# A change to a kernel

A Trainium2 kernel in Tile for eight cores. Each change is traced through the code before it is run; then its result is given, and at the end why.

## The inputs

From the reference program:

~~~python
D_MODEL = 2048
BATCH = 1
SEQ = 256
DEPTH = 1
MIX_WIDTH = D_MODEL
ATTN_WIDTH = MIX_WIDTH // 2
SSM_WIDTH = MIX_WIDTH - ATTN_WIDTH
HEAD_DIM = 64
N_Q_HEADS = ATTN_WIDTH // HEAD_DIM
KV_RATIO = 8
N_KV_HEADS = N_Q_HEADS // KV_RATIO
KV_DIM = N_KV_HEADS * HEAD_DIM
WINDOW = 128
SSM_GROUP = 16
N_SSM_GROUPS = SSM_WIDTH // SSM_GROUP
STATE = 64
IN_COLS = ATTN_WIDTH + 2 * KV_DIM + SSM_WIDTH
D_FF = ((8 * D_MODEL // 3 + 255) // 256) * 256
CONV_WIDTH = 3
EPS = 1e-6
NEG = -1e30
kernel_name = "hybrid_swa_s5_convffn_sandwich_adaln"
~~~

The reference program's inputs, by name, type and shape, before any split over the cores:

~~~text
x: bfloat16 [1, 256, 2048]
c: bfloat16 [1, 2048]
w_ada: bfloat16 [1, 2048, 12288]
b_ada: bfloat16 [1, 12288]
g_pre_mix: bfloat16 [1, 2048]
g_post_mix: bfloat16 [1, 2048]
w_in: bfloat16 [1, 2048, 2304]
attn_sinks: bfloat16 [1, 16]
lam_re: bfloat16 [1, 64, 64]
lam_im: bfloat16 [1, 64, 64]
log_step: bfloat16 [1, 64]
ssm_b_re: bfloat16 [1, 64, 64, 16]
ssm_b_im: bfloat16 [1, 64, 64, 16]
ssm_c_re: bfloat16 [1, 64, 16, 64]
ssm_c_im: bfloat16 [1, 64, 16, 64]
ssm_d: bfloat16 [1, 64, 16]
w_glu: bfloat16 [1, 1024, 1024]
g_attn_out: bfloat16 [1, 1024]
g_ssm_out: bfloat16 [1, 1024]
w_out: bfloat16 [1, 2048, 2048]
g_pre_ffn: bfloat16 [1, 2048]
g_post_ffn: bfloat16 [1, 2048]
w_up: bfloat16 [1, 2048, 11264]
conv_w: bfloat16 [1, 3, 11264]
conv_b: bfloat16 [1, 11264]
w_down: bfloat16 [1, 5632, 2048]
~~~

## The kernel

This version passes the check below. Parts that the changes do not touch are left out, as marked.

~~~python
import math
from concourse import mybir
import concourse.bass as bass
BF = mybir.dt.bfloat16
F32 = mybir.dt.float32
ALU = mybir.AluOpType
ACTF = mybir.ActivationFunctionType
AX = mybir.AxisListType
M8 = ("core_a", "core_b", "hbm")
EPS = 1e-6
MAGIC = 12582912.0
TWO_PI = 6.283185
def input_shard_spec():
    return {
        "attn_sinks": (None, M8),
        "lam_re": (None, M8, None),
        "lam_im": (None, M8, None),
        "log_step": (None, M8),
        "ssm_b_re": (None, M8, None, None),
        "ssm_b_im": (None, M8, None, None),
        "ssm_c_re": (None, M8, None, None),
        "ssm_c_im": (None, M8, None, None),
# ... lines 23 to 27 left out
def kernel(tc, ins, outs):
    nc = tc.nc
    V, A, G, T, SY = nc.vector, nc.scalar, nc.gpsimd, nc.tensor, nc.sync
    pid = SY.partition_id()
    pidv = V.partition_id()
    out = outs[0]
    def dep(inst, on):
        tc.add_manual_dep(
            inst.ins, on.ins.name,
            mybir.DependencyInfo(mybir.DependencyClass.Sync, mybir.DependencyReason.DATA),
            reason="load order",
        )
# ... lines 40 to 42 left out
    ):
        def bank(name, dt=F32, shape=None):
            shape = shape or [128, 512 if dt == F32 else 1024]
            return PS.tile(shape, dt, name=name, tag="b")
        am = P.tile([128, 8, 4], F32, name="am")
        ar = P.tile([128, 8, 6], F32, name="ar")
        ag = P.tile([128, 8, 2], F32, name="ag")
        zg = P.tile([128, 8, 256], BF, name="zg")
        qs = P.tile([128, 8, 4], F32, name="qs")
        rM = [P.tile([128, 8, 256], BF, name=f"rM{i}") for i in range(2)]
        hg = P.tile([128, 8, 2, 256], BF, name="hg")
        yg = [P.tile([p_, 8, 256], BF, name=f"yg{i}") for i, p_ in enumerate((128, 64, 64))]
# ... lines 55 to 58 left out
        ) as cc:
            sem = list(cc.sems)
            def gather(dst, src, i):
                cc.remote_dma_broadcast_einops(dst, src, remote_sem=sem[i], repeat="R p f -> S p R f")
                cc.wait_inc(sem[i], 16, acquire=[dst])
            def scatter(dst, src, i):
                cc.remote_dma_broadcast_einops(dst, src, remote_sem=sem[i], rearrange="R p S f -> S p R f")
                cc.wait_inc(sem[i], 16, acquire=[dst])
            with tc.sbuf_pool(name="early", bufs=1) as E:
                vecs = E.tile([128, 128], BF, name="vecs")
                lam = E.tile([8, 3, 64], BF, name="lam")
                wam = E.tile([128, 16, 512], BF, name="wam")
                x_sb = E.tile([128, 2, 2048], BF, name="x_sb")
                wu_ = E.tile([128, 16, 128], BF, name="wu_")
                wkv = E.tile([128, 16, 256], BF, name="wkv")
                wq = E.tile([128, 16, 128], BF, name="wq")
                hT = E.tile([128, 16, 256], BF, name="hT")
                wout = E.tile([128, 2, 2048], BF, name="wout")
                wglu = E.tile([128, 8, 128], BF, name="wglu")
                war = E.tile([128, 16, 768], BF, name="war")
                xo = E.tile([32, 2048], BF, name="xo")
                cvec = E.tile([88, 2, 64], BF, name="cvec")
                wgf = P.tile([128, 16, 256], BF, name="wgf")
# ... lines 82 to 91 left out
                badav = E.tile([96, 128], BF, name="badav")
                SY.dma_start(badav[:], ins["b_ada"][0].rearrange("(k p) -> k p", p=128))
                SY.dma_start(vecs[16:32], ins["g_pre_mix"][0].rearrange("(k p) -> k p", p=128))
                dvec = E.tile([128, 1], BF, name="dvec")
                vec2 = E.tile([128, 128], BF, name="vec2")
                sinkb = E.tile([128, 2], BF, name="sinkb")
# ... lines 98 to 101 left out
                ident = P.tile([128, 128], BF, name="ident")
                G.memset(ident[:], 1.0)
                G.affine_select(ident[:], ident[:], pattern=[[-1, 128]], compare_op=ALU.is_equal, fill=0.0, base=0, channel_multiplier=1)
                braw = E.tile([128, 2, 4, 16], BF, name="braw")
                G.dma_start(braw[:, 0], ins["ssm_b_re"][0].rearrange("(gp g2) p h -> (g2 p) gp h", g2=2))
                G.dma_start(braw[:, 1], ins["ssm_b_im"][0].rearrange("(gp g2) p h -> (g2 p) gp h", g2=2))
                NB = 64
                iot = E.tile([128, NB], mybir.dt.int32, name="iot")
                G.iota(iot[:], pattern=[[1, NB]], base=0, channel_multiplier=0)
                iotf = E.tile([128, NB], F32, name="iotf")
                G.tensor_copy(iotf[:], iot[:])
                craw = E.tile([128, 2, 2, 64], BF, name="craw")
                for i, nme in enumerate(("ssm_c_re", "ssm_c_im")):
                    G.dma_start(craw[:, i, 0], ins[nme][0].rearrange("g h p -> (g h) p"))
                sel = E.tile([128, 2, 64], BF, name="sel")
                mh = P.tile([128, 1], F32, name="mh")
                V.memset(mh[:], -0.5)
                wz = P.tile([128, 512], BF, name="wz")
                V.memset(wz[:], 0.0)
                epst = P.tile([128, 1], F32, name="epst")
                V.memset(epst[:], EPS)
                dum = P.tile([128, 2], F32, name="dum")
                V.memset(dum[:], 0.5)
                eb = E.tile([128, 2, 4, 4, 2, 16], BF, name="eb")
                V.memset(eb[:], 0.0)
                ce = E.tile([128, 2, 4, 2, 16], BF, name="ce")
# ... lines 128 to 130 left out
                identf = E.tile([8, 8], F32, name="identf")
                V.tensor_copy(identf[:], ident[0:8, 0:8])
                ca = E.tile([128, 2, 4, 4, 2, 16], BF, name="ca")
                V.memset(ca[:], 0.0)
                uz = E.tile([128, 4, 4, 64], BF, name="uz")
                V.memset(uz[:], 0.0)
                kt_sb = E.tile([128, 4, 128], BF, name="kt_sb")
                V.memset(kt_sb[:], 0.0)
                on2 = E.tile([128, 2], BF, name="on2")
# ... lines 140 to 142 left out
                on1 = E.tile([128, 1], BF, name="on1")
                V.memset(on1[:], 1.0 / 1024)
                ones = E.tile([128, 128], BF, name="ones")
                V.memset(ones[:], 1.0)
                o2048 = P.tile([128, 128], BF, name="o2048")
                V.memset(o2048[:], 1.0 / 2048)
                def table(fn):
                    A.activation(dum[:, 1:2], dum[:, 0:1], fn)
                def warm(n):
                    wps_ = bank("warm")
                    for _ in range(n):
                        T.matmul(wps_[:], lhsT=ident[:], rhs=wz[:], start=True, stop=True)
                table(ACTF.Tanh)
                dt = E.tile([8, 1], F32, name="dt")
                A.activation(dt[:], lam[:, 2, 0:1], ACTF.Exp)
                lf = E.tile([8, 4, 2, 64], F32, name="lf")
# ... lines 159 to 166 left out
                lt = E.tile([128, 4, 4], F32, name="lt")
# ... lines 168 to 173 left out
                cT = E.tile([128, 16], F32, name="cT")
                V.tensor_copy(cT[:], vps[:, 0:16])
                fr = E.tile([128, 4, 4], F32, name="fr")
# ... lines 177 to 181 left out
                NA = 20 + 4 * NB
                ang = E.tile([128, 2, NA], F32, name="ang")
                rnd = E.tile([128, 2, NA], F32, name="rnd")
                pw = E.tile([128, 4, 5], F32, name="pw")
                p4 = E.tile([128, 4], F32, name="p4")
                p4r = E.tile([128, 4], F32, name="p4r")
                ssq = E.tile([128, 2], F32, name="ssq")
                xrs = E.tile([128, 2], F32, name="xrs")
                mg = E.tile([128, 4, 5], F32, name="mg")
                cth = E.tile([128, 16], F32, name="cth")
                cact = P.tile([128, 16], BF, name="cact")
# ... lines 193 to 215 left out
                bl = E.tile([128, 2, 4, 16], F32, name="bl")
                blt = E.tile([128, 2, 2, 4, 16], F32, name="blt")
# ... lines 218 to 224 left out
                dec = E.tile([128, 2, 4, 64], F32, name="dec")
# ... lines 226 to 228 left out
                xp = E.tile([128, 2, 4, 64], BF, name="xp")
                G.memset(xp[:, :, :, 0:1], 0.0)
                sc = E.tile([128, 2, NA], F32, name="sc")
                pam = bank("pam")
                def ada_mix(k0, k1):
                    for k in range(k0, k1):
                        for m in range(4):
                            T.matmul(pam[:, m:m + 1], lhsT=wam[:, k, 128 * m:128 * m + 128], rhs=cact[:, k:k + 1], start=(k == 0 and m == 0), stop=(k == 15), skip_group_check=True)
                def x_tr(n, q):
                    tp = bank("tp", BF, [128, 8, 128])
                    for k in range(8):
                        T.transpose(tp[:, k], x_sb[:, n, 128 * (8 * q + k):128 * (8 * q + k) + 128], ident[:])
                    dst = hT[:, 8 * q:8 * q + 8, 128 * n:128 * n + 128]
                    if (n, q) == (1, 0):
                        V.tensor_copy(dst, tp[:])
                    else:
                        A.copy(dst, tp[:])
# ... lines 246 to 250 left out
                ak = E.tile([128, 2, 4, 5], F32, name="ak")
                V.tensor_tensor(ak[:, 0], mg[:], sc5[:, 1], ALU.mult)
                V.tensor_tensor(ak[:, 1], mg[:], sc5[:, 0], ALU.mult)
                gk = E.tile([128, 2, 4, 4], F32, name="gk")
                V.tensor_tensor(gk[:], ak[:, :, :, 1:5], ak[:, :, :, 0:4], ALU.subtract)
                tb = E.tile([128, 4, 4, 4, 16], F32, name="tb")
                S4 = [128, 4, 4, 16]
                def bk(ap):
                    return ap.rearrange("p g k -> p k g").unsqueeze(3).broadcast_to(S4)
                def bb(i):
                    return bl[:, i].unsqueeze(1).broadcast_to(S4)
# ... lines 262 to 272 left out
                s4 = E.tile([128, 4], F32, name="s4")
# ... lines 274 to 279 left out
                badaT = P.tile([128, 96], F32, name="badaT")
                gT = P.tile([128, 128], F32, name="gT")
# ... lines 282 to 288 left out
                mask = E.tile([128, 3, 128], BF, name="mask")
# ... lines 290 to 301 left out
                cst = E.tile([128, 2, 4, 16], BF, name="cst")
# ... lines 303 to 308 left out
                rs_ = E.tile([128, 2, 256], BF, name="rs_")
# ... lines 310 to 323 left out
                def ld_war(q):
                    war_ld.append(SY.dma_start(war[:, 2 * q:2 * q + 2], wadr[:, 2 * q:2 * q + 2, bass.ds(pid * 768 + 4096, 768)]))
                ld_war(0)
                ld_war(1)
                wout1_ld = SY.dma_start(wout[:, 1], wo[bass.ds(pid * 128 + 1024, 128), :])
                SY.dma_start(xo[:], ins["x"][0][bass.ds(pid * 32, 32), :])
                for q in range(2, 8):
                    ld_war(q)
                wps = [bank(f"wps{i}", BF, [128, 4, 128]) for i in range(2)]
                wb = E.tile([128, 2, 4, 128], BF, name="wb")
# ... lines 334 to 340 left out
                amv = E.tile([128, 32], F32, name="amv")
                V.tensor_tensor(amv[:], am[:].rearrange("p r f -> p (r f)"), badaT[:, 0:32], ALU.add)
                a1 = E.tile([128, 16], F32, name="a1")
# ... lines 344 to 356 left out
                rc = E.tile([128, 256], BF, name="rc")
                G.tensor_copy(rc[:], sc[:, 1, 20:])
                tcx = E.tile([128, 4, 4, 4, 16], F32, name="tcx")
                def ba(i):
                    return ak[:, i, :, 1:5].rearrange("p g k -> p k g").unsqueeze(3).broadcast_to(S4)
                def bc(i):
                    return cst[:, i].unsqueeze(1).broadcast_to(S4)
# ... lines 364 to 372 left out
                u = E.tile([128, 4, 64], BF, name="u")
                A.copy(u[:], pu[:].rearrange("p (c j) -> p j c", j=4))
                for gp in range(4):
                    sl = slice(32 * gp, 32 * gp + 32)
                    V.tensor_copy(uz[sl, gp], u[sl])
                dvf = E.tile([128, 1], F32, name="dvf")
                V.tensor_copy(dvf[:], dvec[:])
                dgD = E.tile([128, 128], BF, name="dgD")
                V.tensor_scalar(dgD[:], ident[:], dvf[:, 0:1], None, ALU.mult)
                for gp in range(4):
                    sl = slice(32 * gp, 32 * gp + 32)
                    A.copy(kt_sb[sl, :, sl], kt_ps[sl, :, sl])
# ... lines 385 to 388 left out
                pwb = E.tile([128, 2, 256], BF, name="pwb")
                for i in range(2):
                    A.copy(pwb[:, i], pw_[i][:].rearrange("p g c -> p (g c)"))
                table(ACTF.Gelu_apprx_tanh)
                vps3 = bank("vps3", BF)
# ... lines 394 to 399 left out
                kb = E.tile([128, 256], BF, name="kb")
                A.copy(kb[:], pk[:])
                kT = E.tile([128, 256], BF, name="kT")
# ... lines 403 to 409 left out
                qT = E.tile([128, 256], BF, name="qT")
                A.mul(qT[:], pq[:], 0.125)
                t1 = E.tile([128, 2, 256], BF, name="t1")
                t2 = E.tile([128, 2, 256], BF, name="t2")
# ... lines 414 to 418 left out
                wr = E.tile([128, 512], BF, name="wr")
                V.tensor_tensor(wr[:], t1[:].rearrange("p i n -> p (i n)"), t2[:].rearrange("p i n -> p (i n)"), ALU.add)
                xs = E.tile([128, 2, 256], BF, name="xs")
                V.tensor_tensor_scan(xs[:].rearrange("p i n -> p (i n)"), dec[:].rearrange("p i g c -> p (i g c)"), wr[:], 0.0, ALU.mult, ALU.add)
                t3 = E.tile([128, 2, 4, 64], BF, name="t3")
                t4 = E.tile([128, 2, 4, 64], BF, name="t4")
# ... lines 425 to 439 left out
                z = E.tile([128, 256], BF, name="z")
# ... lines 441 to 444 left out
                sinkf = E.tile([128, 2], F32, name="sinkf")
                mx = E.tile([128, 2, 2], F32, name="mx")
                ngm = E.tile([128, 2, 2], F32, name="ngm")
                rsum = E.tile([128, 2, 2], F32, name="rsum")
                es = E.tile([128, 2, 2], F32, name="es")
                rinv = E.tile([128, 2, 2], F32, name="rinv")
                attn = E.tile([128, 256], BF, name="attn")
# ... lines 452 to 462 left out
                pr = E.tile([128, 2, 384], BF, name="pr")
# ... lines 464 to 472 left out
                zh = E.tile([128, 256], BF, name="zh")
# ... lines 474 to 478 left out
                vv = E.tile([128, 2, 2, 64], BF, name="vv")
                for d in range(2):
                    V.tensor_copy(vv[:, :, d], pv[:, :, bass.ds((pidv // 4) * 64, 64)])
                pT = E.tile([128, 2, 3, 128], BF, name="pT")
                def p_tr(hh):
                    tp = bank("tpp", BF, [128, 3, 128])
                    for q in range(3):
                        T.transpose(tp[:, q], pr[:, hh, 128 * q:128 * q + 128], ident[:])
                    if hh:
                        A.copy(pT[:, hh], tp[:])
                    else:
                        V.tensor_copy(pT[:, hh], tp[:])
# ... lines 491 to 494 left out
                gth = E.tile([128, 256], BF, name="gth")
                A.activation(gth[:], pg[:], ACTF.Tanh, scale=0.5)
                rinv2 = E.tile([128, 2, 2], F32, name="rinv2")
# ... lines 498 to 500 left out
                dgr = E.tile([128, 2, 2, 64], F32, name="dgr")
                G.tensor_copy(dgr[:], rinv[:].rearrange("p h n -> p n h").unsqueeze(3).broadcast_to([128, 2, 2, 64]))
                p_tr(1)
                ssm = E.tile([128, 256], BF, name="ssm")
                sqs = [E.tile([128, 256], BF, name=f"sq{i}") for i in range(2)]
                V.scalar_tensor_tensor(ssm[:], gth[:], 1.0, zh[:], ALU.add, ALU.mult)
                V.tensor_tensor(sqs[0][:], ssm[:], ssm[:], ALU.mult)
                for hh in range(2):
                    b = slice(64 * hh, 64 * hh + 64)
                    po = bank("po", F32, [128, 256])
# ... lines 511 to 517 left out
                V.tensor_tensor(sqs[1][:], attn[:], attn[:], ALU.mult)
# ... lines 519 to 522 left out
                for n in range(2):
                    T.matmul(pst[:, n:n + 1], lhsT=sqs[0][:, 128 * n:128 * n + 128], rhs=on1[:], start=(n == 0), stop=True, skip_group_check=True)
                warm(1)
                for n in range(2):
                    T.matmul(pst[:, 2 + 2 * n:4 + 2 * n], lhsT=sqs[1][:, 128 * n:128 * n + 128], rhs=on2[:], start=False, stop=True, skip_group_check=True)
                st = E.tile([128, 4], F32, name="stk")
                sth = E.tile([128, 2, 2], F32, name="sth")
# ... lines 530 to 533 left out
                dep(war_ld[5], st_i)
                table(ACTF.Sqrt)
                V.tensor_scalar(wout[:, 1], wout[:, 1], gT[:, 81:82], None, ALU.mult)
                par = bank("par")
                def ada_rest(k0, k1):
                    for k in range(k0, k1):
                        for m in range(6):
                            T.matmul(par[:, m:m + 1], lhsT=war[:, k, 128 * m:128 * m + 128], rhs=cact[:, k:k + 1], start=(k == 0 and m == 0), stop=(k == 15), skip_group_check=True)
# ... lines 542 to 544 left out
                xoT = P.tile([128, 2, 256], BF, name="xoT")
                warm(6)
                cvT = P.tile([128, 4, 11], F32, name="cvT")
# ... lines 548 to 553 left out
                rr = E.tile([128, 4], F32, name="rr")
# ... lines 555 to 557 left out
                dg = E.tile([128, 4, 128], BF, name="dg")
                rb = rr[:].unsqueeze(2).broadcast_to([128, 4, 128])
                V.tensor_copy(dg[:, 0:2], rb[:, 0:2])
                for n in range(2):
                    A.mul(dg[:, 2 + n], dgr[:, n].rearrange("p h c -> p (h c)"), rr[:, 2 + n:3 + n])
# ... lines 563 to 565 left out
                def hv(ap, h):
                    return ap.rearrange("p (s h t) -> p s h t", h=2, t=16)[:, :, h]
                sas = [E.tile([128, 2, 128], BF, name=f"sa{i}") for i in range(2)]
# ... lines 569 to 572 left out
                xsq = E.tile([128, 16, 32], BF, name="xsq")
                A.activation(xsq[:].rearrange("p k t -> p (k t)"), xops[:].rearrange("p k t -> p (k t)"), ACTF.Square)
                ssn, atn = sas
                mS = [E.tile([128, 8, 256], BF, name=f"mS{i}") for i in range(2)]
                groups = ((0, 4), (4, 8), (8, 12), (12, 14), (14, 16))
                def proj(h, gi):
                    k0, k1 = groups[gi]
                    pm = bank("pm", F32, [128, k1 - k0, 128])
                    for kt in range(k0, k1):
                        T.matmul(pm[:, kt - k0], lhsT=wout[:, 1, 128 * kt:128 * kt + 128], rhs=ssn[:, h], start=(kt == k0), stop=False, skip_group_check=True)
                        T.matmul(pm[:, kt - k0], lhsT=wout[:, 0, 128 * kt:128 * kt + 128], rhs=atn[:, h], start=False, stop=True, skip_group_check=True)
                    return pm
                def proj_out(h, gi, pm, e):
                    k0, k1 = groups[gi]
                    dv = mS[h][:].rearrange("p s (k t) -> p k s t", t=16)
                    src = pm[:].rearrange("p k (s t) -> p k s t", t=16)
                    return A.copy(dv[:, k0:k1], src) if e else V.tensor_copy(dv[:, k0:k1], src)
# ... lines 590 to 592 left out
                ada_rest(0, 16)
                s8 = E.tile([128, 6], F32, name="s8")
# ... lines 595 to 599 left out
                sxq = P.tile([128, 32], F32, name="sxq")
                V.tensor_scalar(sxq[:], pxq[:, 0:32], EPS, None, ALU.add)
                def bt(t):
                    return t[:].unsqueeze(1).broadcast_to([128, 16, 16])
                def k3(ap):
                    return ap.rearrange("p (k t) -> p k t", t=16)
                a6 = P.tile([128, 48], F32, name="a6")
                V.tensor_tensor(a6[:].rearrange("p (r f) -> p r f", f=6), ar[:], badaT[:, 32:80].rearrange("p (r f) -> p r f", f=6), ALU.add)
                c1 = P.tile([128, 16, 16], BF, name="c1")
                c2 = P.tile([128, 16, 16], BF, name="c2")
                c3 = P.tile([128, 16, 16], BF, name="c3")
                c4 = P.tile([128, 2, 16, 8], BF, name="c4")
                def ex(ap):
                    return ap.unsqueeze(2).broadcast_to([128, 16, 16])
                cs = P.tile([128, 3, 16], F32, name="cs")
# ... lines 615 to 618 left out
                xc2 = P.tile([128, 2, 256], BF, name="xc2")
# ... lines 620 to 623 left out
                tts = [P.tile([128, 256], BF, name=f"tt{h}") for h in range(2)]
                s3s = [P.tile([128, 16, 3, 16], BF, name=f"s3{h}") for h in range(2)]
                tcs = [P.tile([128, 256], BF, name=f"tc2{h}") for h in range(2)]
                has = [P.tile([128, 256], BF, name=f"ha{h}") for h in range(2)]
                hos = [P.tile([128, 256], BF, name=f"ho{h}") for h in range(2)]
                rqs = [P.tile([128, 16], F32, name=f"rq{h}") for h in range(2)]
                n1s = [P.tile([128, 16], F32, name=f"n1{h}") for h in range(2)]
                n2s = [P.tile([128, 16], F32, name=f"n2{h}") for h in range(2)]
                r1s = [P.tile([128, 16], BF, name=f"r1{h}") for h in range(2)]
                r2s = [P.tile([128, 16], BF, name=f"r2{h}") for h in range(2)]
                psts = {}
                def mix_in(h):
                    tt, s3, tc2 = tts[h], s3s[h], tcs[h]
                    ps = bank("psm", F32, [128, 256])
                    for r in range(8):
                        T.matmul(ps[:], lhsT=ident[:], rhs=rM[h][:, r], start=(r == 0), stop=(r == 7))
                    V.tensor_tensor(tt[:], ps[:], c1f, ALU.mult)
                    A.activation(s3[:, :, 0], k3(ps[:]), ACTF.Square)
                    V.tensor_tensor(s3[:, :, 1], k3(tt[:]), k3(xoT[:, h]), ALU.mult)
                    A.activation(s3[:, :, 2], k3(tt[:]), ACTF.Square)
                    V.tensor_tensor(tc2[:], tt[:], c2f, ALU.mult)
                def mix_st(h):
                    pst = psts[h] = bank("pst")
                    for kt in range(16):
                        T.matmul(pst[:, 0:48], lhsT=o2048[:], rhs=s3s[h][:, kt].rearrange("p a t -> p (a t)"), start=(kt == 0), stop=(kt == 15))
                def mix_r1(h):
                    A.activation(rqs[h][:], psts[h][:, 0:16], ACTF.Sqrt, bias=epst[:, 0:1])
                    with nc.allow_low_precision(reason="the scale multiplies bf16 values"):
                        V.reciprocal(r1s[h][:], rqs[h][:])
                def mix_r2(h):
                    pst, r1, n1, n2, ha = psts[h], r1s[h], n1s[h], n2s[h], has[h]
                    V.tensor_tensor(n1[:], pst[:, 32:48], r1[:], ALU.mult)
                    V.tensor_tensor(k3(ha[:]), k3(tcs[h][:]), bt(r1), ALU.mult)
                    V.scalar_tensor_tensor(n2[:], pst[:, 16:32], 2.0, n1[:], ALU.mult, ALU.add)
                    V.tensor_tensor(ha[:], ha[:], xc2[:, h], ALU.add)
                    V.tensor_tensor(n2[:], n2[:], r1[:], ALU.mult)
                    V.tensor_tensor(n2[:], n2[:], sxq[:, 16 * h:16 * h + 16], ALU.add)
                    V.tensor_scalar(n2[:], n2[:], EPS, None, ALU.max)
                    V.reciprocal(n2[:], n2[:])
                    A.activation(r2s[h][:], n2[:], ACTF.Sqrt)
                def mix_h(h):
                    V.tensor_tensor(k3(hos[h][:]), k3(has[h][:]), bt(r2s[h]), ALU.mult)
                    ho_i = V.tensor_tensor(hos[h][:], hos[h][:], c3f, ALU.add)
                    gather(hg[:, :, h], hos[h][:], (5, 8)[h])
                    return ho_i
                mix_in(0)
# ... lines 670 to 677 left out
                g4 = proj(1, 4)
                proj_out(1, 2, g2, 1)
                proj_out(1, 4, g4, 1)
                mix_r2(0)
                mS_i = proj_out(1, 3, g3, 0)
                scatter(rM[1][:], mS[1][:], 3)
# ... lines 684 to 686 left out
                warm(2)
                mix_st(1)
                mix_r1(1)
                mix_r2(1)
                ho1_i = mix_h(1)
                table(ACTF.Gelu_apprx_tanh)
            with tc.sbuf_pool(name="late", bufs=1, reuse_waits="tile") as L:
# ... lines 694 to 696 left out
                for i, (vg, e0, e1) in enumerate(cuts):
                    wup[i] = L.tile([128, 16, e1 - e0], BF, name=f"wup{i}")
                    for h in range(2):
                        k8 = slice(8 * h, 8 * h + 8)
                        wup_ld[i, h] = SY.dma_start(wup[i][:, k8], wur[:, k8, bass.ds(pid * 704 + 5632 * vg + e0, e1 - e0)])
                dep(wup_ld[0, 0], s8_i)
                dep(wup_ld[1, 0], ho0_i)
                dep(wup_ld[2, 0], ho1_i)
                def up_cols(m):
                    if m == 5:
                        return ((3, 640 - 256, 64), (0, 0, 64))
                    vg, c = (0, 128 * m) if m < 5 else (1, 128 * m - 704)
                    for i, (v, e0, e1) in enumerate(cuts):
                        if v == vg and e0 <= c and c + 128 <= e1:
                            return ((i, c - e0, 128),)
                wdn = L.tile([128, 6, 2048], BF, name="wdn")
# ... lines 713 to 716 left out
                wdn_ld.append(SY.dma_start(wdn[0:64, 5], wdr[bass.ds(pid * 704 + 640, 64), :]))
                SY.dma_start(wgf[:], wadr[:, :, bass.ds(pid * 256 + 10240, 256)])
                x1 = [L.tile([128, 2, 16, 8], BF, name=f"x1{h}") for h in range(2)]
                for h in range(2):
                    G.tensor_tensor(k3(tts[h][:]), k3(tts[h][:]), bt(r1s[h]), ALU.mult)
                    G.tensor_tensor(x1[h][:].rearrange("p b t a -> p a b t"), tts[h][:].rearrange("p (a b t) -> p a b t", b=2, t=16), xoT[:, h].rearrange("p (a b t) -> p a b t", b=2, t=16), ALU.add)
                G.memset(wdn[64:128, 5], 0.0)
                ff = L.tile([128, 6, 256], BF, name="ff")
# ... lines 725 to 727 left out
                pfs = {}
                def up_mm(m, h, ks=range(16)):
                    if m not in pfs:
                        pfs[m] = bank("pf", F32, [128, 8, 2, 16])
                    o = 0
                    for c_, c, w in up_cols(m):
                        for k in ks:
                            lhsT = wup[c_][:, k, c:c + w]
                            if h is None:
                                T.matmul(pfs[m][o:o + w], lhsT=lhsT, rhs=hg[:, :, :, 16 * k:16 * k + 16], start=(k == 0), stop=(k == 15), skip_group_check=True)
                            else:
                                T.matmul(pfs[m][o:o + w, :, h], lhsT=lhsT, rhs=hg[:, :, h, 16 * k:16 * k + 16], start=(k == 0 and h == 0), stop=(k == 15), skip_group_check=True)
                        o += w
                def up_conv(m):
                    ps = pfs[m][:].rearrange("p s h t -> p (s h t)")
                    t = L.tile([128, 256], BF, name=f"cv{m}")
                    A.activation(t[:], ps, ACTF.Identity, bias=cvT[:, 3, m:m + 1], scale=cvT[:, 2, m:m + 1])
                    V.scalar_tensor_tensor(t[:, 1:256], ps[:, 0:255], cvT[:, 1, m:m + 1], t[:, 1:256], ALU.mult, ALU.add)
                    V.scalar_tensor_tensor(t[:, 2:256], ps[:, 0:254], cvT[:, 0, m:m + 1], t[:, 2:256], ALU.mult, ALU.add)
                    cv[m] = t
                def up_tile(m):
                    if m in pfs:
                        up_mm(m, 1)
                    else:
                        up_mm(m, None)
                    up_conv(m)
                def gate_half(i, lo):
                    m = 5 + i if not lo else 6 + i
                    src = slice(64, 128) if not lo else slice(0, 64)
                    dst = slice(0, 64) if not lo else slice(64, 128)
                    if i not in gl:
                        gl[i] = L.tile([128, 256], BF, name=f"gl{i}")
                    A.activation(gl[i][dst], cv[m][src], ACTF.Gelu_apprx_tanh)
                def prod(i):
                    n = 128 if i < 5 else 64
                    V.tensor_tensor(ff[0:n, i], gl[i][0:n], cv[i][0:n], ALU.mult)
                for m in (6, 7):
                    up_mm(m, 0)
                for k0 in (0, 8):
                    for m in (0, 1):
                        up_mm(m, 0, range(k0, k0 + 8))
                up_tile(6)
                gate_half(0, True)
# ... lines 771 to 789 left out
                sF = [L.tile([128, 8, 16 * (t1 - t0)], BF, name=f"sF{i}") for i, (t0, t1) in enumerate(pieces)]
                rF = (rM[0][:], rM[1][:, :, 0:128], rM[1][:, :, 128:256])
                pds = {}
                def down(i, b, a0, a1, ks, first, last, e):
                    t0, t1 = pieces[i]
                    n = t1 - t0
                    key = (i, b, a0)
                    if first:
                        pds[key] = bank("pd", F32, [128, a1 - a0, 8 * n])
                    ps = pds[key]
                    for a in range(a0, a1):
                        kt = 2 * a + b
                        for k in ks:
                            rhs = ff[:, k].rearrange("p (s t) -> p s t", t=32)[:, :, t0:t1]
                            T.matmul(ps[:, a - a0], lhsT=wdn[:, k, 128 * kt:128 * kt + 128], rhs=rhs, start=(first and a == a0 and k == ks[0]), stop=(last and k == ks[-1]), skip_group_check=True)
                    if last:
                        src = ps[:].rearrange("p a (s t) -> p a s t", t=n)
                        dst = sF[i][:].rearrange("p s (b t a) -> p b a s t", b=2, a=8)[:, b, a0:a1]
                        if e:
                            A.copy(dst, src)
                        else:
                            V.tensor_copy(dst, src)
                ov = out[0].rearrange("(r t) (a f) -> (t a) r f", t=32, a=8)
                tails = {}
                def tail_sum(i):
                    n = pieces[i][1] - pieces[i][0]
                    if i:
                        psf = bank("psf", F32, [128, 2, n, 8])
                        for r in range(8):
                            T.matmul(psf[:].rearrange("p b t a -> p (b t a)"), lhsT=ident[:], rhs=rF[i][:, r], start=(r == 0), stop=(r == 7))
                    else:
                        q4 = L.tile([128, 4, 256], BF, name="q4")
                        psf = L.tile([128, 2, n, 8], BF, name="q1")
                        V.tensor_tensor(q4[:], rF[i][:, 0:4], rF[i][:, 4:8], ALU.add)
                        V.tensor_tensor(q4[:, 0:2], q4[:, 0:2], q4[:, 2:4], ALU.add)
                        V.tensor_tensor(psf[:].rearrange("p b t a -> p (b t a)"), q4[:, 0], q4[:, 1], ALU.add)
                    fsq = L.tile([128, 2, n, 8], BF, name=f"fsq{i}")
                    fc = L.tile([128, 2, n, 8], BF, name=f"fc{i}")
                    A.activation(fsq[:], psf[:], ACTF.Square)
                    V.tensor_tensor(fc[:], psf[:], c4[:, :, 0:n], ALU.mult)
                    tails[i] = fsq, fc
                def tail_r(i):
                    t0, t1 = pieces[i]
                    n = t1 - t0
                    fsq, fc = tails[i]
                    p3 = bank("p3")
                    for b in range(2):
                        for a in range(8):
                            T.matmul(p3[:, 0:n], lhsT=o2048[:], rhs=fsq[:, b, :, a], start=(b == 0 and a == 0), stop=(b == 1 and a == 7))
                    r3f = L.tile([128, n], F32, name=f"r3f{i}")
                    A.activation(r3f[:], p3[:, 0:n], ACTF.Sqrt, bias=epst[:, 0:1])
                    r3 = L.tile([128, n], BF, name=f"r3{i}")
                    with nc.allow_low_precision(reason="the scale multiplies bf16 values"):
                        V.reciprocal(r3[:], r3f[:])
                    x2 = L.tile([128, 2, n, 8], BF, name=f"x2{i}")
                    V.tensor_tensor(fc[:], fc[:], r3[:].unsqueeze(1).unsqueeze(3).broadcast_to([128, 2, n, 8]), ALU.mult)
                    V.tensor_tensor(x2[:], fc[:], x1[t0 // 16][:, :, t0 % 16:t0 % 16 + n], ALU.add)
                    tails[i] = x2
                def tail_y(i):
                    t0, t1 = pieces[i]
                    n8 = 8 * (t1 - t0)
                    yps = bank("yps", BF, [n8, 2, 128])
                    for b in range(2):
                        T.transpose(yps[:, b], tails[i][:, b].rearrange("p t a -> p (t a)"), ident[:])
                    yo = L.tile([n8, 256], BF, name=f"yo{i}")
                    A.copy(yo[:], yps[:].rearrange("p q f -> p (q f)"))
                    gather(yg[i][:], yo[:], (7, 10, 14)[i])
                def tail_out(i, e):
                    t0, t1 = pieces[i]
                    e.dma_start(ov[8 * t0:8 * t1], yg[i][:])
# ... lines 860 to 875 left out
                s2 = L.tile([128, 2], F32, name="s2")
                A.copy(s2[:], pag[:, 0:2])
                gather(ag[:], s2[:], 12)
                a2 = L.tile([128, 16], F32, name="a2")
                G.tensor_tensor(a2[:].rearrange("p (r f) -> p r f", f=2), ag[:], badaT[:, 80:96].rearrange("p (r f) -> p r f", f=2), ALU.add)
                G.tensor_scalar(a2[:], a2[:], 1.0, None, ALU.add)
                G.tensor_tensor(cs[:, 2], a2[:], g_post2, ALU.mult)
                G.tensor_copy(c4[:], cs[:, 2].rearrange("p (a b) -> p b a", b=2).unsqueeze(2).broadcast_to([128, 2, 16, 8]))
                down(1, 0, 0, 8, every, True, True, 1)
                down(1, 1, 0, 4, every, True, True, 0)
# ... lines 886 to 889 left out
                tail_r(0)
# ... lines 891 to 896 left out
                warm(2)
                tail_r(1)
                tail_sum(2)
                tail_y(1)
                tail_out(1, SY)
                tail_r(2)
# ... lines 903 to 905 left out
~~~

## The check

Each version is built for the chip and then run in the instruction-level simulator with its race detector on. The run must end, and the outputs must be finite and agree with the reference within bounds. A version can fail by a data race, a semaphore race, a deadlock, NaN or inf, wrong values, a read of memory that it has not written, or a refusal by the build. The simulator fills memory that was never written with NaN and refuses most reads of bytes that still belong to an earlier tile. Tile gives a tile its slot at its first write; tiles of one tag take their slots in the order in which the code first writes them, while other ready work may be reordered; a deadlock over slots is found when the kernel is built.

## Change 1, to the kernel above

~~~diff
--- before.py
+++ after.py
@@ -322,12 +322,12 @@
                 SY.dma_start(wout[:, 0], wo[bass.ds(pid * 128, 128), :])
                 war_ld = []
                 def ld_war(q):
-                    war_ld.append(SY.dma_start(war[:, 2 * q:2 * q + 2], wadr[:, 2 * q:2 * q + 2, bass.ds(pid * 768 + 4096, 768)]))
-                ld_war(0)
-                ld_war(1)
+                    war_ld.append(SY.dma_start(war[:, q], wadr[:, q, bass.ds(pid * 768 + 4096, 768)]))
+                for q in range(4):
+                    ld_war(q)
                 wout1_ld = SY.dma_start(wout[:, 1], wo[bass.ds(pid * 128 + 1024, 128), :])
                 SY.dma_start(xo[:], ins["x"][0][bass.ds(pid * 32, 32), :])
-                for q in range(2, 8):
+                for q in range(4, 16):
                     ld_war(q)
                 wps = [bank(f"wps{i}", BF, [128, 4, 128]) for i in range(2)]
                 wb = E.tile([128, 2, 4, 128], BF, name="wb")
@@ -374,14 +374,11 @@
                 A.copy(u[:], pu[:].rearrange("p (c j) -> p j c", j=4))
                 for gp in range(4):
                     sl = slice(32 * gp, 32 * gp + 32)
-                    V.tensor_copy(uz[sl, gp], u[sl])
+                    (A.copy if gp == 3 else V.tensor_copy)(uz[sl, gp], u[sl])
                 dvf = E.tile([128, 1], F32, name="dvf")
                 V.tensor_copy(dvf[:], dvec[:])
                 dgD = E.tile([128, 128], BF, name="dgD")
                 V.tensor_scalar(dgD[:], ident[:], dvf[:, 0:1], None, ALU.mult)
-                for gp in range(4):
-                    sl = slice(32 * gp, 32 * gp + 32)
-                    A.copy(kt_sb[sl, :, sl], kt_ps[sl, :, sl])
                 pw_ = [bank(f"pw{i}", F32, [128, 4, 64]) for i in range(2)]
                 for i in range(2):
                     for j in range(4):
@@ -389,6 +386,9 @@
                 pwb = E.tile([128, 2, 256], BF, name="pwb")
                 for i in range(2):
                     A.copy(pwb[:, i], pw_[i][:].rearrange("p g c -> p (g c)"))
+                for gp in range(4):
+                    sl = slice(32 * gp, 32 * gp + 32)
+                    A.copy(kt_sb[sl, :, sl], kt_ps[sl, :, sl])
                 table(ACTF.Gelu_apprx_tanh)
                 vps3 = bank("vps3", BF)
                 T.transpose(vps3[:, 0:80], vec2[0:80, :], ident[0:80, 0:80])
@@ -484,10 +484,7 @@
                     tp = bank("tpp", BF, [128, 3, 128])
                     for q in range(3):
                         T.transpose(tp[:, q], pr[:, hh, 128 * q:128 * q + 128], ident[:])
-                    if hh:
-                        A.copy(pT[:, hh], tp[:])
-                    else:
-                        V.tensor_copy(pT[:, hh], tp[:])
+                    V.tensor_copy(pT[:, hh], tp[:])
                 p_tr(0)
                 pg = bank("pg", F32, [128, 256])
                 for r in range(8):
@@ -504,7 +501,6 @@
                 ssm = E.tile([128, 256], BF, name="ssm")
                 sqs = [E.tile([128, 256], BF, name=f"sq{i}") for i in range(2)]
                 V.scalar_tensor_tensor(ssm[:], gth[:], 1.0, zh[:], ALU.add, ALU.mult)
-                V.tensor_tensor(sqs[0][:], ssm[:], ssm[:], ALU.mult)
                 for hh in range(2):
                     b = slice(64 * hh, 64 * hh + 64)
                     po = bank("po", F32, [128, 256])
@@ -515,14 +511,15 @@
                         A.copy(attn[b], po[b])
                     else:
                         V.tensor_copy(attn[b], po[b])
+                A.activation(sqs[0][:], ssm[:], ACTF.Square)
                 V.tensor_tensor(sqs[1][:], attn[:], attn[:], ALU.mult)
                 vps4 = bank("vps4", BF)
                 T.transpose(vps4[:, 80:168], cvec[:].rearrange("r d p -> r (d p)"), ident[0:88, 0:88])
                 acts = (ssm, attn)
                 pst = bank("pstk")
+                warm(1)
                 for n in range(2):
                     T.matmul(pst[:, n:n + 1], lhsT=sqs[0][:, 128 * n:128 * n + 128], rhs=on1[:], start=(n == 0), stop=True, skip_group_check=True)
-                warm(1)
                 for n in range(2):
                     T.matmul(pst[:, 2 + 2 * n:4 + 2 * n], lhsT=sqs[1][:, 128 * n:128 * n + 128], rhs=on2[:], start=False, stop=True, skip_group_check=True)
                 st = E.tile([128, 4], F32, name="stk")
@@ -531,7 +528,7 @@
                 V.tensor_copy(st[:, 0:2], pst[:, 0:2])
                 st_i = V.reduce_sum(st[:, 2:4], sth[:], AX.X)
                 gather(qs[:], st[:], 9)
-                dep(war_ld[5], st_i)
+                dep(war_ld[9], st_i)
                 table(ACTF.Sqrt)
                 V.tensor_scalar(wout[:, 1], wout[:, 1], gT[:, 81:82], None, ALU.mult)
                 par = bank("par")
@@ -543,6 +540,7 @@
                 for kt in range(16):
                     T.transpose(xops[:, kt], xo[:, 128 * kt:128 * kt + 128], ident[0:32, 0:32])
                 xoT = P.tile([128, 2, 256], BF, name="xoT")
+                ada_rest(0, 4)
                 warm(6)
                 cvT = P.tile([128, 4, 11], F32, name="cvT")
                 for vg in range(2):
@@ -558,8 +556,8 @@
                 dg = E.tile([128, 4, 128], BF, name="dg")
                 rb = rr[:].unsqueeze(2).broadcast_to([128, 4, 128])
                 V.tensor_copy(dg[:, 0:2], rb[:, 0:2])
-                for n in range(2):
-                    A.mul(dg[:, 2 + n], dgr[:, n].rearrange("p h c -> p (h c)"), rr[:, 2 + n:3 + n])
+                A.mul(dg[:, 3], dgr[:, 1].rearrange("p h c -> p (h c)"), rr[:, 3:4])
+                V.tensor_scalar(dg[:, 2], dgr[:, 0].rearrange("p h c -> p (h c)"), rr[:, 2:3], None, ALU.mult)
                 pbs = [bank(f"pb{i}", F32, [128, 256]) for i in range(2)]
                 for n in range(4):
                     T.matmul(pbs[n // 2][:, 128 * (n % 2):128 * (n % 2) + 128], lhsT=dg[:, n], rhs=ident[:], start=True, stop=True)
@@ -590,7 +588,7 @@
                 for gi in range(5):
                     proj_out(0, gi, proj(0, gi), gi % 2)
                 scatter(rM[0][:], mS[0][:], 2)
-                ada_rest(0, 16)
+                ada_rest(4, 16)
                 s8 = E.tile([128, 6], F32, name="s8")
                 s8_i = A.copy(s8[:], par[:, 0:6])
                 gather(ar[:], s8[:], 4)
@@ -666,6 +664,7 @@
                     ho_i = V.tensor_tensor(hos[h][:], hos[h][:], c3f, ALU.add)
                     gather(hg[:, :, h], hos[h][:], (5, 8)[h])
                     return ho_i
+                warm(2)
                 mix_in(0)
                 g0 = proj(1, 0)
                 proj_out(1, 0, g0, 1)
@@ -677,19 +676,13 @@
                 g3 = proj(1, 3)
                 g4 = proj(1, 4)
                 proj_out(1, 2, g2, 1)
+                proj_out(1, 3, g3, 1)
                 proj_out(1, 4, g4, 1)
                 mix_r2(0)
-                mS_i = proj_out(1, 3, g3, 0)
                 scatter(rM[1][:], mS[1][:], 3)
                 ho0_i = mix_h(0)
                 warm(4)
                 mix_in(1)
-                warm(2)
-                mix_st(1)
-                mix_r1(1)
-                mix_r2(1)
-                ho1_i = mix_h(1)
-                table(ACTF.Gelu_apprx_tanh)
             with tc.sbuf_pool(name="late", bufs=1, reuse_waits="tile") as L:
                 wur = ins["w_up"][0].rearrange("(k p) n -> p k n", p=128)
                 wup, wup_ld = {}, {}
@@ -700,8 +693,7 @@
                         k8 = slice(8 * h, 8 * h + 8)
                         wup_ld[i, h] = SY.dma_start(wup[i][:, k8], wur[:, k8, bass.ds(pid * 704 + 5632 * vg + e0, e1 - e0)])
                 dep(wup_ld[0, 0], s8_i)
-                dep(wup_ld[1, 0], ho0_i)
-                dep(wup_ld[2, 0], ho1_i)
+                dep(wup_ld[1, 1], ho0_i)
                 def up_cols(m):
                     if m == 5:
                         return ((3, 640 - 256, 64), (0, 0, 64))
@@ -716,11 +708,6 @@
                     wdn_ld.append(SY.dma_start(wdn[:, q], wdr[bass.ds(pid * 704 + 128 * q, 128), :]))
                 wdn_ld.append(SY.dma_start(wdn[0:64, 5], wdr[bass.ds(pid * 704 + 640, 64), :]))
                 SY.dma_start(wgf[:], wadr[:, :, bass.ds(pid * 256 + 10240, 256)])
-                x1 = [L.tile([128, 2, 16, 8], BF, name=f"x1{h}") for h in range(2)]
-                for h in range(2):
-                    G.tensor_tensor(k3(tts[h][:]), k3(tts[h][:]), bt(r1s[h]), ALU.mult)
-                    G.tensor_tensor(x1[h][:].rearrange("p b t a -> p a b t"), tts[h][:].rearrange("p (a b t) -> p a b t", b=2, t=16), xoT[:, h].rearrange("p (a b t) -> p a b t", b=2, t=16), ALU.add)
-                G.memset(wdn[64:128, 5], 0.0)
                 ff = L.tile([128, 6, 256], BF, name="ff")
                 V.memset(ff[64:128, 5], 0.0)
                 cv = {}
@@ -747,6 +734,8 @@
                     cv[m] = t
                 def up_tile(m):
                     if m in pfs:
+                        if m > 7:
+                            up_mm(m, 0, range(8, 16))
                         up_mm(m, 1)
                     else:
                         up_mm(m, None)
@@ -761,11 +750,24 @@
                 def prod(i):
                     n = 128 if i < 5 else 64
                     V.tensor_tensor(ff[0:n, i], gl[i][0:n], cv[i][0:n], ALU.mult)
-                for m in (6, 7):
-                    up_mm(m, 0)
+                up_mm(6, 0)
+                mix_st(1)
+                mix_r1(1)
+                mix_r2(1)
+                ho1_i = mix_h(1)
+                table(ACTF.Gelu_apprx_tanh)
+                dep(wup_ld[2, 1], ho1_i)
+                x1 = [L.tile([128, 2, 16, 8], BF, name=f"x1{h}") for h in range(2)]
+                for h in range(2):
+                    G.tensor_tensor(k3(tts[h][:]), k3(tts[h][:]), bt(r1s[h]), ALU.mult)
+                    G.tensor_tensor(x1[h][:].rearrange("p b t a -> p a b t"), tts[h][:].rearrange("p (a b t) -> p a b t", b=2, t=16), xoT[:, h].rearrange("p (a b t) -> p a b t", b=2, t=16), ALU.add)
+                G.memset(wdn[64:128, 5], 0.0)
+                up_mm(7, 0)
                 for k0 in (0, 8):
                     for m in (0, 1):
                         up_mm(m, 0, range(k0, k0 + 8))
+                for m in (8, 9, 10):
+                    up_mm(m, 0, range(8))
                 up_tile(6)
                 gate_half(0, True)
                 gate_half(1, False)
@@ -828,31 +830,31 @@
                     A.activation(fsq[:], psf[:], ACTF.Square)
                     V.tensor_tensor(fc[:], psf[:], c4[:, :, 0:n], ALU.mult)
                     tails[i] = fsq, fc
-                def tail_r(i):
+                x1T = [L.tile([8 * (t1 - t0), 256], BF, name=f"x1T{i}") for i, (t0, t1) in enumerate(pieces)]
+                def x1_tr(i, e):
+                    t0, t1 = pieces[i]
+                    n = t1 - t0
+                    xps = bank("xps", BF, [8 * n, 2, 128])
+                    for b in range(2):
+                        T.transpose(xps[:, b], x1[t0 // 16][:, b, t0 % 16:t0 % 16 + n].rearrange("p t a -> p (t a)"), ident[:])
+                    src = xps[:].rearrange("p b f -> p (b f)")
+                    A.copy(x1T[i][:], src) if e else V.tensor_copy(x1T[i][:], src)
+                def tail_y(i):
                     t0, t1 = pieces[i]
                     n = t1 - t0
                     fsq, fc = tails[i]
-                    p3 = bank("p3")
+                    p3 = bank("p3", F32, [8 * n, 1])
                     for b in range(2):
                         for a in range(8):
-                            T.matmul(p3[:, 0:n], lhsT=o2048[:], rhs=fsq[:, b, :, a], start=(b == 0 and a == 0), stop=(b == 1 and a == 7))
-                    r3f = L.tile([128, n], F32, name=f"r3f{i}")
-                    A.activation(r3f[:], p3[:, 0:n], ACTF.Sqrt, bias=epst[:, 0:1])
-                    r3 = L.tile([128, n], BF, name=f"r3{i}")
-                    with nc.allow_low_precision(reason="the scale multiplies bf16 values"):
-                        V.reciprocal(r3[:], r3f[:])
-                    x2 = L.tile([128, 2, n, 8], BF, name=f"x2{i}")
-                    V.tensor_tensor(fc[:], fc[:], r3[:].unsqueeze(1).unsqueeze(3).broadcast_to([128, 2, n, 8]), ALU.mult)
-                    V.tensor_tensor(x2[:], fc[:], x1[t0 // 16][:, :, t0 % 16:t0 % 16 + n], ALU.add)
-                    tails[i] = x2
-                def tail_y(i):
-                    t0, t1 = pieces[i]
-                    n8 = 8 * (t1 - t0)
-                    yps = bank("yps", BF, [n8, 2, 128])
+                            T.matmul(p3[:], lhsT=fsq[:, b, :, a:a + 1].broadcast_to([128, n, 8]), rhs=o2048[:, 0:1], start=(b == 0 and a == 0), stop=(b == 1 and a == 7))
+                    yps = bank("yps", BF, [8 * n, 2, 128])
                     for b in range(2):
-                        T.transpose(yps[:, b], tails[i][:, b].rearrange("p t a -> p (t a)"), ident[:])
-                    yo = L.tile([n8, 256], BF, name=f"yo{i}")
-                    A.copy(yo[:], yps[:].rearrange("p q f -> p (q f)"))
+                        T.transpose(yps[:, b], fc[:, b].rearrange("p t a -> p (t a)"), ident[:])
+                    r3 = L.tile([8 * n, 1], F32, name=f"r3{i}")
+                    A.activation(r3[:], p3[:], ACTF.Sqrt, bias=epst[0:8 * n, 0:1])
+                    V.reciprocal(r3[:], r3[:])
+                    yo = L.tile([8 * n, 256], BF, name=f"yo{i}")
+                    V.scalar_tensor_tensor(yo[:], yps[:].rearrange("p b f -> p (b f)"), r3[:, 0:1], x1T[i][:], ALU.mult, ALU.add)
                     gather(yg[i][:], yo[:], (7, 10, 14)[i])
                 def tail_out(i, e):
                     t0, t1 = pieces[i]
@@ -881,24 +883,24 @@
                 G.tensor_scalar(a2[:], a2[:], 1.0, None, ALU.add)
                 G.tensor_tensor(cs[:, 2], a2[:], g_post2, ALU.mult)
                 G.tensor_copy(c4[:], cs[:, 2].rearrange("p (a b) -> p b a", b=2).unsqueeze(2).broadcast_to([128, 2, 16, 8]))
+                x1_tr(0, 0)
                 down(1, 0, 0, 8, every, True, True, 1)
                 down(1, 1, 0, 4, every, True, True, 0)
                 down(1, 1, 4, 8, every, True, True, 1)
                 scatter(rF[1], sF[1][:], 11)
                 tail_sum(0)
                 down(2, 0, 0, 8, every, True, True, 1)
-                tail_r(0)
                 down(2, 1, 0, 4, every, True, True, 0)
                 down(2, 1, 4, 8, every, True, True, 1)
                 scatter(rF[2], sF[2][:], 13)
                 tail_y(0)
                 tail_out(0, SY)
                 tail_sum(1)
-                warm(2)
-                tail_r(1)
-                tail_sum(2)
+                x1_tr(1, 1)
+                x1_tr(2, 1)
+                warm(1)
                 tail_y(1)
                 tail_out(1, SY)
-                tail_r(2)
+                tail_sum(2)
                 tail_y(2)
                 tail_out(2, A)
~~~

### Trace

1. The hunks, in the diff's order.
 - `war` loads: eight two-slab DMAs become sixteen one-slab DMAs; `war_ld` grows to 16 entries.
 - `uz` for gp 3 moves to ScalarE; the `kt_sb` copies from `kt_ps` move below `pw_`/`pwb`.
 - `p_tr` copies only on VectorE.
 - `sqs[0]` is computed by a ScalarE Square after the `po` copies; `warm(1)` moves ahead of the `pstk` matmuls.
 - `dep` moves to `war_ld[9]`; `ada_rest` is split into (0,4) and (4,16); `dg[:, 2]` moves to VectorE.
 - `warm(2)` is added before `mix_in(0)`; the g3 copy moves earlier and `mS_i` goes.
 - The h=1 mix steps move into the late pool after `up_mm(6, 0)`; the wup deps become `[1, 1]` and `[2, 1]`; `x1` and the `wdn` memset follow them.
 - First halves of m=8,9,10 are issued early; `up_tile` completes them.
 - `tail_r` is folded into `tail_y`; new `x1T`, `x1_tr`, `p3` of [8n,1].

2. `war`. The calls give q=0..3, then 4..15, each filling `war[:, q]` [128,768], so all 16 slabs are written once. `dep(war_ld[9], st_i)` holds slab 9 until `st_i`. Could `st_i` wait for something behind slab 9? `st_i` comes from `sth` and `pstk`, which use `sqs`, not `war`. `ada_rest(0, 4)` reads slabs 0..3, and it is coded after `st_i`. Even a wait on all of `war` would end. An edge onto a later-traced instruction is the same kind as the old `war_ld[5]` edge, and the graph stays acyclic.

3. `par`. The trip k=0, m=0 has `start=True`; m=1..5 at k=0 have `start=False`, where the bits of their columns have just been cleared, so they overwrite. k=4 resumes with `start=False` and adds; k=15 ends. The Trainium skill's PSUM page says `first_mm` clears the whole bank, so another group in this bank would matter; `par` owns its bank until `s8` reads it. Longer holding costs one slot beside `xops`, `vps4`, `pbs` and one `pm`, none of which needs `par` freed.

4. `uz`, `kt_sb`. `uz[sl, 3]` is [32,4,64] and so is `u[sl]`; the zero memset precedes it. On ScalarE the order is `u`, `uz` gp 3, `pwb`, `kt_sb`. `pwb` waits for matmuls on `uz`, whose ScalarE write is earlier in the queue, so no loop arises. Does the `pw_` matmul read `kt_sb`? Its line is left out; the output [128,4,64] and the tiles `wb`, `uz` suit a state projection, while `kt_sb` is a [128,4,128] kernel for `z`, coded later. That operand cannot be quoted.

5. Attention pieces. `p_tr` reads one PSUM tile on VectorE, legal. `sqs[0]` is written before its first reader, `lhsT=sqs[0][...]`. The warm tile is now first written before `pstk`; nobody reads it. `pstk` keeps its single `start=(n == 0)`, so columns 2..5 still meet clear bits. `dg` receives 0:2, 3 and 2: every quarter is written before `lhsT=dg[:, n]`; `rr[:, 2:3]` is a [128,1] fp32 scalar.

6. `mS`. All five groups of h=1 are copied before `scatter(rM[1][:], mS[1][:], 3)`, g3 as before. `mS_i` has no printed reader after removal. Lines 771-789 are partly left out and are not guessed at.

7. Late move: does any h=1 step read early-pool memory after that pool closed? In SBUF, `mix_st(1)` reads `o2048` and `s3s`; `mix_r1` reads `epst` and `rqs`; `mix_r2` reads `r1s`, `tcs`, `has`, `xc2`, `sxq`, `n1s`, `n2s`; `mix_h` reads `has`, `r2s`, `c3f` over `c3`, and `hos`, then writes `hg`. Each tile comes from `P.tile`. `mix_in(1)`, the user of `rM[1]`, stayed inside. `x1` reads `tts`, `r1s` and `xoT`, also P, and sits after `mix_r1(1)` writes `r1s[1]`.

8. Load cycle. SyncE order is wup (0,0),(0,1),(1,0),(1,1),(2,0),(2,1),(3,*). (1,1) waits `ho0_i`; (2,1) waits `ho1_i`. What does `ho1_i` need? `mix_st(1)` stands behind `up_mm(6, 0)` on TensorE. For m=6, c=64 in vg 1. `up_cols(5)` places vg 1 from 0 in cut 0, but the end of cut 0 is in a left-out line; if it covers 192, only loads (0,0) and (0,1) are needed, and those wait only for `s8_i`. The early memory under `wup` is last used by code before the pool closes. For m=8 (c=320), 9 and 10 the early half uses k 0..7, supplied by the first-half load without the new dep if they lie in cut 2. No path returns to `ho1_i`.

9. PSUM slots. First writes run pfs6, pst, pfs7, pfs0, pfs1, pfs8, pfs9, pfs10: eight tiles, and `pst` frees after `mix_r2(1)`, which needs none of the later ones. Seven `pf` tiles then live until `up_tile(6)` frees one. PSUM has eight banks; the pool's `bufs` line is left out, so eight is presumed. A tile such as m=2 then finds a slot.

10. Accumulation for m=8. k=0, h=0 starts and clears; k=1..7 add; `up_tile(8)` runs k=8..15 for h=0, then h=1 for k=0..15. h=1, k=0 has `start=False` on cleared columns and overwrites. 16 contributions reach each half. m=6 and 7 still take h=0 in full, so `m > 7` is the right gate. m=0 and 1 get 0..7 and 8..15 as before.

11. Cross-core. `gather(..., 8)` writes only `hg[:, :, 1]`; `up_mm(6, 0)` reads `hg[:, :, 0]`, disjoint. Reuse of `rM[1]` as `rF[1]`: a sender of `rF[1]` needs `ff`, hence h=1 from every core, hence each core's `ho1`, which comes after its `mix_in(1)` had read `rM[1]`. Semaphore 8 still has one gather and one wait.

12. Tail values. Pieces have n=16, 8, 8 by the `yg` shapes. `lhsT=fsq[:, b, :, a:a + 1].broadcast_to([128, n, 8])` gives 8n columns ordered (t, copy), 128, 64, 64. With `o2048[:, 0:1]` the output row (t, copy) is the sum over partitions of fsq[b,t,a]/2048; over 16 trips that is the mean over 2048 features, equal for all eight copies. `yps` rows come from `(t a)`, the same row order, with columns (b, f). `x1T` is built with rows (t a) and columns (b f); piece 1 takes `x1[1]` t 0:8, piece 2 takes 8:16. So `yps * r3 + x1T` equals the old `fc*r3 + x1`, transposed.

13. Legality. `scalar_tensor_tensor` has one PSUM tensor, an SBUF [8n,1] fp32 scalar and SBUF `x1T`; the Vector rule of at most one PSUM tensor input holds. All start at partition 0. `r3` is fp32, so no low-precision guard is needed. The stationary operand with an inner step of zero is new here: its partitions come from dim 0, and the SBUF page describes later dims as step/count pairs; the skill's weight-load page gives a column step range from -1,023 to 1,024, which admits zero. Whether the builder takes a three-dimensional `lhsT` is not shown.

14. Remaining names. No `tail_r` call survives. `tails[i]` stays the pair `fsq, fc`, which `tail_y` unpacks. `x1_tr(0, 0)` precedes `tail_y(0)`, and `x1_tr(1..2)` precede `tail_y(1)`. `tail_sum(2)` precedes `tail_y(2)`. Pool growth is under half a KiB.

15. Weighing. No fault follows from the printed lines. The riskiest new access is the zero-step stationary operand in `p3`, closed in value by `broadcast_to([128, n, 8])` matching the `(t a)` rows of `yps`; next is the slot count, at eight with `pst`. The expectation is a pass, with the builder's view of that operand as the main doubt.

Verdict before the run: it passes the check (chance of passing: 79 in 100).

### Result

The version was refused by the build.

~~~text
AssertionError: matmul: the stationary operand (lhsT) lowers to [[256, 128], [8, 16], [0, 8]], which must be a [K, M] pattern with exactly one free dimension (got 3 dims including the partition dim); slice or rearrange lhsT so its free dims merge (the compiler back end: "RHS AP can only have one free dimension")
~~~

## Trying a fix

The message refuses `lhsT=fsq[:, b, :, a:a + 1].broadcast_to([128, n, 8])` in the new `tail_y`. The first pair, [256, 128], is the partitions of `fsq`, whose row holds 2 * 16 * 8 elements for piece 0. [8, 16] steps over t and [0, 8] repeats each value. No single step expresses eight repeats followed by a jump of 8, so two free dims remain where the build takes one. Step 13 left this open. One repair is to supply 8n contiguous stationary columns in (t, copy) order. Summing `fsq` over a into fp32 and writing each sum back to all eight a positions supplies them; `fsq[:, b]` then merges, as `fc[:, b]` does for its transpose. Two matmuls, one per b, finish the sum. Dropping the broadcast alone would give n rows, not 8n.

~~~diff
--- before.py
+++ after.py
@@ -844,8 +844,11 @@
                     n = t1 - t0
                     fsq, fc = tails[i]
+                    fs = L.tile([128, 2 * n], F32, name=f"fs{i}")
+                    fsv = fsq[:].rearrange("p b t a -> p (b t) a")
+                    V.reduce_sum(fs[:], fsv, AX.X)
+                    V.tensor_copy(fsv, fs[:].unsqueeze(2).broadcast_to([128, 2 * n, 8]))
                     p3 = bank("p3", F32, [8 * n, 1])
                     for b in range(2):
-                        for a in range(8):
-                            T.matmul(p3[:], lhsT=fsq[:, b, :, a:a + 1].broadcast_to([128, n, 8]), rhs=o2048[:, 0:1], start=(b == 0 and a == 0), stop=(b == 1 and a == 7))
+                        T.matmul(p3[:], lhsT=fsq[:, b].rearrange("p t a -> p (t a)"), rhs=o2048[:, 0:1], start=(b == 0), stop=(b == 1))
                     yps = bank("yps", BF, [8 * n, 2, 128])
                     for b in range(2):
~~~

Every stationary operand in `tail_y` now has one free dim of 8n elements, and each output row receives the sum over 128 partitions, two b and eight a, divided by 2048. `fsq` is rewritten only after the reduction has read it. The extra bf16 rounding of the sums is small, and `fs` adds 256 bytes per partition over three pieces. The main risk is a second fault that the refusal hid, in PSUM slots, SBUF space or the moved `wup` edges. Chance of passing: 80 in 100.

The patched version passed the check.

The run confirms that the build accepts the merged operand and that the values stay within bounds; the patched version was not run on a chip. The patch cures the fault and keeps the change's folded tail. It gives up the broadcast done inside the matmul: two VectorE operations now stand between `fsq` and `p3`, and the sums are rounded to bf16. The try asked for contiguous columns, which is stricter than the message: one free dimension is enough, and its elements need not be adjacent. No other printed stationary operand shows this slip. The other hunks passed together, not each alone.

## Why change 1 failed

The deciding rule comes from the build's message: outside `perf_mode=DoubleRow`, a matmul's stationary operand has, once its free dims are merged, one partition dimension and exactly one free dimension. Two free dims, each with a count above 1, merge only if the outer step equals the inner step times the inner count, and here 8 is not 0 · 8. Before the change the dense `o2048[:]` was the stationary operand, and `fsq[:, b, :, a]` was the moving one.

On a chip. The build refuses this version, so no program exists and nothing reaches a chip.

The trace in hindsight. Step 13 reached the exact place and let it go: "a column step range from -1,023 to 1,024, which admits zero". That range is a fast-weight-load condition on a single step between columns, and says nothing of a pattern with two. The same step admitted "Whether the builder takes a three-dimensional `lhsT` is not shown", and step 15 kept that as "the main doubt", yet called the access "closed in value" by the row order, which answers a different question.

The printed code hints at the difference: moving operands such as `hg[:, :, :, 16 * k:16 * k + 16]` keep several free dims, while stationary operands printed with their slices, such as `wdn[:, k, 128 * kt:128 * kt + 128]`, have one run. Step 12's algebra was right, but could not decide legality. The patched version keeps its row order and its mean.

To carry over. When a change puts a sliced, rearranged or broadcast view in the `lhsT` of a matmul without DoubleRow, write its step and count pairs and check that all free dims merge into one; correct values and a legal single step do not show that.
